# A change to a kernel

A Trainium2 kernel in Tile. Each change is traced through the code before it is run; then its result is given, and at the end why.

## The inputs

From the reference program:

~~~python
D_MODEL = 1024
BATCH = 1
SEQ = 512
DEPTH = 2
N_MIXERS = 2
RMS_EPS = 1e-6
GM_CHUNK = 128
GM_WIDTH = 2 * D_MODEL
GM_GROUPS = 8
GM_GROUP_DIM = GM_WIDTH // GM_GROUPS
RET_QK_DIM = 256
RET_HEADS = D_MODEL // RET_QK_DIM
RET_V_DIM = 2 * D_MODEL // RET_HEADS
RET_CHUNK = 128
ROPE_BASE = 10000.0
D_FF = 4 * D_MODEL
N_A = (DEPTH + 1) // 2
N_B = DEPTH // 2
kernel_name = "hybrid_gmlp_retention_trunk"
_drawn_inputs = setup_inputs
def setup_inputs(seed: int = 0) -> dict:
    key = jax.random.key(seed)
    ks = jax.random.split(key, 16)
    f32 = jnp.float32
    nrm = lambda k, shape, scale: jax.random.normal(k, shape, f32) * scale
    return {
        "x": nrm(ks[0], (BATCH, SEQ, D_MODEL), 1.0),
        "norm_mix_g": 1.0 + nrm(ks[1], (DEPTH, D_MODEL), 0.02),
        "norm_ffn_g": 1.0 + nrm(ks[2], (DEPTH, D_MODEL), 0.02),
        "a_w_in": nrm(ks[3], (N_A, D_MODEL, 2 * GM_WIDTH), D_MODEL ** -0.5),
        "a_b_in": nrm(ks[4], (N_A, 2 * GM_WIDTH), 0.02),
        "a_v_norm_g": 1.0 + nrm(ks[5], (N_A, GM_WIDTH), 0.02),
        "a_w_s": nrm(ks[6], (N_A, GM_GROUPS, GM_CHUNK, GM_CHUNK), GM_CHUNK ** -0.5),
        "a_b_s": 1.0 + nrm(ks[7], (N_A, GM_GROUPS, GM_CHUNK), 0.02),
        "a_w_out": nrm(ks[8], (N_A, GM_WIDTH, D_MODEL), GM_WIDTH ** -0.5),
        "b_w_in": nrm(ks[9], (N_B, D_MODEL, 2 * RET_HEADS * (RET_QK_DIM + RET_V_DIM)), D_MODEL ** -0.5),
        "b_head_norm_g": 1.0 + nrm(ks[10], (N_B, RET_HEADS * RET_V_DIM), 0.02),
        "b_w_out": nrm(ks[11], (N_B, RET_HEADS * RET_V_DIM, D_MODEL), (RET_HEADS * RET_V_DIM) ** -0.5),
        "mlp_w1": nrm(ks[12], (DEPTH, D_MODEL, D_FF), D_MODEL ** -0.5),
        "mlp_w2": nrm(ks[13], (DEPTH, D_FF, D_MODEL), D_FF ** -0.5),
        "final_norm_g": 1.0 + nrm(ks[14], (D_MODEL,), 0.02),
    }
def setup_inputs(seed=0):
    import zlib
    import numpy as np
    out = dict(_drawn_inputs(seed))
    spreads = {}
    factors = {'a_b_in': 2.947,
     'a_v_norm_g': 16.573,
     'a_b_s': 18.127,
     'b_head_norm_g': 147.601,
     'final_norm_g': 23.462,
     'norm_ffn_g': 4.578}
    for name, (base, spread) in spreads.items():
        noise = np.random.default_rng([zlib.crc32(name.encode()), seed]).standard_normal(out[name].shape)
        drawn = base * np.exp(spread * noise) if base else spread * noise
        out[name] = __import__('jax').numpy.asarray(drawn.astype(out[name].dtype))
    for name, factor in factors.items():
        out[name] = (out[name] * factor).astype(out[name].dtype)
    return out
~~~

## The kernel

This version passes the check below. Parts that the changes do not touch are left out, as marked.

~~~python
from contextlib import ExitStack
import numpy as np
import concourse.bass as bass
import concourse.tile as tile
from concourse import mybir
from concourse.masks import make_identity
from concourse._compat import with_exitstack
F32 = mybir.dt.float32
F32R = mybir.dt.float32r
I32 = mybir.dt.int32
AF = mybir.ActivationFunctionType
ALU = mybir.AluOpType
PSUM = bass.MemoryType.PSUM
P = 128
T = 512
D = 1024
KD = D // P
NT = T // P
FF = 4096
GW = 2048
H = 4
DK = 256
DV = 512
EPS = 1e-6
class Raw:
    def __init__(self, src, parts=1, adds=(), over=None):
        self.src, self.parts, self.tile, self.done = src, parts, None, 0
        self.adds, self.over, self.next, self.slot, self.split, self.uses = adds, over, None, None, 0, 0
        self.extra = True
        self.after = 0
        if over is not None:
            over.next = self
    def free(self):
        return self.split >= self.uses and (self.next is None or self.next.free())
class Piece:
    def __init__(self, raw, view, shape, raws=(), make=None, over=None):
        self.raws, self.view, self.shape = [raw, *raws], view, shape
        self.make, self.over = make, over
        self.src = self.hi = self.lo = None
def pieces_f(w, rows, cols):
    out = []
    for c in range(cols[0], cols[1], 256):
        raw = Raw(w[rows[0] : rows[1], c : c + 256].rearrange("(k p) n -> p k n", p=P))
        for i in range(2):
            out.append(Piece(raw, (slice(None), slice(None), slice(i * P, (i + 1) * P)), [P, 8, P]))
    return out
def pieces_t(w, rows, cols, parts=1):
    out = []
    for r in range(rows[0], rows[1], 512):
        raw = Raw(w[r : r + 512, cols[0] : cols[1]].rearrange("(k p) n -> p k n", p=P), parts)
        for i in range(2):
            out.append(Piece(raw, (slice(None), slice(2 * i, 2 * i + 2), slice(None)), [P, 2, 512]))
    return out
def pieces_o(w, rows, cols):
    out = []
    for c in range(cols[0], cols[1], 512):
        raw = Raw(w[rows[0] : rows[1], c : c + 512].rearrange("(k p) n -> p k n", p=P))
        for i in range(2):
            out.append(Piece(raw, (slice(None), slice(None), slice(i * 256, (i + 1) * 256)), [P, 4, 256]))
    return out
@with_exitstack
def trunk(ctx, tc, x, norm_mix_g, norm_ffn_g, a_w_in, a_b_in, a_v_norm_g, a_w_s, a_b_s, a_w_out,
# ... lines 63 to 65 left out
    keep = ctx.enter_context(tc.tile_pool(name="keep", bufs=1))
    wts = ctx.enter_context(tc.tile_pool(name="wts", bufs=3))
    bigp = ctx.enter_context(tc.tile_pool(name="bigp", bufs=17))
    work = ctx.enter_context(tc.tile_pool(name="work", bufs=2))
    psum = ctx.enter_context(tc.tile_pool(name="psum", bufs=6, space=PSUM))
    dram = ctx.enter_context(tc.tile_pool(name="dram", bufs=1, space=bass.MemoryType.DRAM))
    LOOK = 3
    extra = []
    def big(shape, dt, name):
        return bigp.tile(shape, dt, tag="big", name=name)
    def tmp(name, tag, bufs=2):
        return work.tile([P, T], F32, tag=tag, name=name, bufs=bufs)
    def zt(name):
        return tmp(name, "z", 4)
    def acc(name):
        return psum.tile([P, 512], F32, tag="acc", name=name, bufs=6)
    def mis(name):
        return psum.tile([P, 512], F32, tag="mis", name=name, bufs=2)
    def f32(ap):
        return ap.bitcast(F32)
    ident = keep.tile([P, P], F32, name="ident")
    onesr = keep.tile([P, P], F32R, name="onesr")
    rows = keep.tile([P, P], F32, name="rows")
    rows2 = keep.tile([16, P], F32, name="rows2")
    gT = keep.tile([P, 80], F32, name="gT")
    wide = keep.tile([P, D], F32, name="wide")
    rbc, r2bc = wide[:, 0:T], wide[:, T:D]
    r4 = keep.tile([P, NT], F32, name="r4")
    ssqv = keep.tile([P, NT, 4], F32, name="ssqv")
    rs4 = keep.tile([P, NT], F32, name="rs4")
    ssf = keep.tile([P, NT, 2], F32, name="ssf")
    ms0 = keep.tile([P, NT], F32, name="ms0")
    mhalf = keep.tile([P, 2 * NT], F32, name="mhalf")
    mone = keep.tile([P, NT], F32, name="mone")
    r2s = keep.tile([P, 2, NT], F32, name="r2s")
    ssh = keep.tile([P, H, NT], F32, name="ssh")
    msh = keep.tile([P, H, NT], F32, name="msh")
    rh = keep.tile([P, H, NT], F32, name="rh")
    ea = keep.tile([P, NT], F32, name="ea")
    keep.tile([P, 276], F32, name="fill")
    tok = [big([P, NT, 512], F32, f"tok{c}") for c in range(2)]
    hH, hL, hF = [None] * KD, [None] * KD, [None] * KD
    whole = [None, None]
# ... lines 109 to 120 left out
    nc.scalar.activation(ssqv[:, 0, :], mhalf[:, 0:NT], AF.Gelu_apprx_tanh)
    nc.scalar.copy(out=onesr, in_=rows)
    MIX, FFN, VG, HG, BU = 0, 16, 32, 48, 64
    order, steps, raws, pending = [], [], [], []
    may, hold = {"extra": True}, []
    pos = {"raw": 0, "piece": 0, "low": 0, "done": 0}
    def load_part(r):
        s = r.src.shape[1] // r.parts
        i = r.done
        nc.sync.dma_start(out=r.tile[:, i * s : (i + 1) * s, :], in_=r.src[:, i * s : (i + 1) * s, :])
        r.done += 1
    def place(r):
        a, shape, name = raws.index(r), [P] + list(r.src.shape[1:]), f"raw{raws.index(r)}"
        if r.next is not None:
            return big(shape, F32, name)
        used = [x.slot for x in raws[:a] if x.slot is not None and not x.free()]
        if used.count("own") < 2:
            r.slot = "own"
            return wts.tile(shape, F32, tag="raw", name=name, bufs=2)
        for i, t in enumerate(extra if r.extra else ()):
            if i not in used:
                r.slot = i
                return t.rearrange("p (a b) -> p a b", a=shape[1])
        return None
    def load_raws():
        while pos["raw"] < len(raws):
            r = raws[pos["raw"]]
            if pos["done"] < r.after:
                return
            if r.over is not None:
                if r.over.split < r.over.uses:
                    return
                r.tile, r.done = r.over.tile, r.parts
            elif r.tile is None:
                t = place(r)
                if t is None:
                    return
                r.tile = t
            while r.done < r.parts:
                load_part(r)
            if hold is not None:
                hold.append(r)
            else:
                add_up(r)
            pos["raw"] += 1
    def add_up(r):
        for src in r.adds:
            nc.gpsimd.dma_start(out=r.tile, in_=src, accum_op=ALU.add)
    def release():
        nonlocal hold
        held, hold = hold, None
        for r in held:
            add_up(r)
    def prep_tiles(i):
        p = order[i]
        p.hi = wts.tile(p.shape, F32R, tag="wH", name=f"wH{i}", bufs=4)
        p.lo = wts.tile(p.shape, F32R, tag="wL", name=f"wL{i}", bufs=3)
# ... lines 178 to 192 left out
    def lower(low):
        while pos["low"] < min(low, len(order)):
            p = order[pos["low"]]
            nc.vector.tensor_sub(out=p.lo, in0=p.src, in1=f32(p.hi))
            for r in p.raws:
                r.split += 1
            pos["low"] += 1
            load_raws()
    def launch(g):
        if next(g, "end") != "end":
            pending.append(g)
    def advance():
        for g in list(pending):
            if next(g, "end") == "end":
                pending.remove(g)
    def flush():
        while pending:
            advance()
    def refill():
        n = pos["done"]
        prep(n + (LOOK if n >= 4 else 1), n + (LOOK - 1 if n >= 4 else 1))
    def step(fn, *ps):
        for p in ps:
            order.append(p)
            for r in p.raws:
                if r not in raws:
                    r.extra = may["extra"]
                    raws.append(r)
            for r in p.raws:
                r.uses += 1
        steps.append((fn, ps))
    def do(fn):
        step(lambda: fn())
    def mm3(ps, ah, al, bh, bl, start, stop, resumed=False):
        for i, (a, b) in enumerate(((ah, bh), (ah, bl), (al, bh))):
            nc.tensor.matmul(ps, lhsT=a, rhs=b, start=start and i == 0, stop=stop and i == 2, skip_group_check=resumed)
    state = {}
    ready = set()
    of = [None, None]
    def fresh_h(k, gcol, full=False):
        b = k // 4
        if of[b] != gcol:
            of[b] = gcol
            if b == 0:
                hH[4:] = hL[4:] = [None] * 4
            for h, n in ((hH, "hH"), (hL, "hL")):
                t = big([P, 4, T], F32R, f"{n}{4 * b}")
                h[4 * b : 4 * b + 4] = [t[:, i, :] for i in range(4)]
            if full:
                t = whole[b] = big([P, 4, T], F32, f"hF{4 * b}")
                hF[4 * b : 4 * b + 4] = [t[:, i, :] for i in range(4)]
    def turn(ps, k, ns=range(NT)):
        for n in ns:
            nc.tensor.transpose(ps[:, n * P : (n + 1) * P], tok[k // 4][:, n, (k % 4) * P : (k % 4 + 1) * P], ident)
    def chunk(k, ps, gcol):
        fresh_h(k, gcol)
        g = gT[:, gcol + k : gcol + k + 1]
        nc.scalar.activation(hH[k], ps, AF.Copy, scale=g)
        nc.vector.scalar_tensor_tensor(out=hL[k], in0=ps, scalar=g, in1=f32(hH[k]), op0=ALU.mult, op1=ALU.subtract)
    def turned_chunk(k, gcol, bank=mis):
        ps = bank(f"ht{k}")
        turn(ps, k)
        chunk(k, ps, gcol)
    def add_parts(b):
        whole[b] = big([P, 4, T], F32, f"hF{4 * b}")
        for i in range(4):
            nc.vector.tensor_add(out=whole[b][:, i, :], in0=f32(hH[4 * b + i]), in1=f32(hL[4 * b + i]))
    def tsq(n, c):
        nc.scalar.activation(tmp(f"tsq{n}{c}", "sq"), tok[c][:, n, :], AF.Square, accum_out=ssf[:, n, c : c + 1])
    def rsqrt(dst, a, n):
        nc.gpsimd.tensor_tensor(out=dst, in0=a, in1=mhalf[:, 0:n], op=ALU.pow)
    def over_tokens(v):
        return v.unsqueeze(2).broadcast_to([P, NT, P])
    def by_token(v):
        return v.rearrange("p (n j) -> p n j", j=P)
    diag_mask = ident.unsqueeze(1).broadcast_to([P, NT, P])
    def split(src, name, low=nc.vector):
        tag = "uz" if src.shape[1] == T else "small"
        hi, lo = [work.tile(list(src.shape), F32R, tag=tag, name=f"{name}_{i}", bufs=2) for i in range(2)]
        nc.scalar.copy(out=hi, in_=src)
        low.tensor_tensor(out=lo, in0=src, in1=f32(hi), op=ALU.subtract)
        return hi, lo
    def sum_squares():
        a = work.tile([P, NT], F32, tag="ms", name="ms", bufs=2)
        nc.vector.tensor_tensor(out=a, in0=ssf[:, :, 0], in1=ssf[:, :, 1], op=ALU.add)
        nc.vector.tensor_scalar(out=a, in0=a, scalar1=1.0 / D, scalar2=EPS, op0=ALU.mult, op1=ALU.add)
        return a
    def root(dst, power):
        a = sum_squares()
        nc.gpsimd.tensor_tensor(out=dst, in0=a, in1=power[:, 0:NT], op=ALU.pow)
    def spread(src, dst, name):
        d = []
        for part in split(src, f"sp_{name}"):
            dg = work.tile([P, T], F32R, tag="uz", name=f"dg{len(d)}_{name}", bufs=2)
            nc.vector.tensor_tensor(out=by_token(dg), in0=diag_mask, in1=over_tokens(f32(part)), op=ALU.mult)
            d.append(dg)
        yield
        ps = mis(f"bc_{name}")
        nc.tensor.matmul(ps, lhsT=onesr, rhs=d[0], start=True, stop=False)
        nc.tensor.matmul(ps, lhsT=onesr, rhs=d[1], start=False, stop=True)
        nc.scalar.copy(out=dst, in_=ps)
    def norm(name):
        root(r4, mhalf)
        yield
        yield from spread(r4, rbc, name)
    def norm_squares():
        root(r2s[:, 0, :], mone)
        nc.vector.tensor_scalar(out=r2s[:, 1, :], in0=r2s[:, 0, :], scalar1=-1.0, scalar2=0.0, op0=ALU.mult, op1=ALU.add)
    def mm_f(p, ps, bH, bL, ks, last):
        for k in ks:
            mm3(ps, p.hi[:, k, :], p.lo[:, k, :], bH[k], bL[k], k == 0, k == last)
    def mm_o(p, t, ps, bH, bL):
        ts = slice(t * P, (t + 1) * P)
        for k in range(4):
            mm3(ps, p.hi[:, k, ts], p.lo[:, k, ts], bH[:, k, :], bL[:, k, :], k == 0, k == 3)
    def feat(p, bufs, evac, name, behind=None, bank=acc, first=False):
        def run(p):
            ps = bank(name)
            mm_f(p, ps, *bufs(), range(8), 7)
            advance()
            refill()
            if first:
                launch(evac(ps))
            if behind:
                behind()
            if not first:
                launch(evac(ps))
        step(run, p)
    def feat_late(p, q, bufs, evacs, name, between=None, behind=None):
        def run(p, q):
            pa, pb = acc(f"{name}a"), acc(f"{name}b")
            flush()
            for i, (r, ps, ks) in enumerate(((p, pa, range(4)), (q, pb, range(4)), (p, pa, range(4, 8)), (q, pb, range(4, 8)))):
                mm_f(r, ps, *bufs(), ks, 7)
                if i == 0 and between:
                    between()
            advance()
            refill()
            if behind:
                behind()
            launch(evacs[0](pa))
            launch(evacs[1](pb))
        step(run, p, q)
    def tokens(plist, bufs, evac, name, behind=None, last=None, banks=(acc,) * 4):
        accs = {}
        behind = behind or {}
        def one(i):
            def run(p):
                if i == 0:
                    for n in range(NT):
                        accs[n] = banks[n](f"{name}_{n}")
                aH, aL = bufs()
                for n in range(NT):
                    s = slice(n * P, (n + 1) * P)
                    for k in range(2):
                        kk = 2 * i + k
                        mm3(accs[n], aH[kk][:, s], aL[kk][:, s], p.hi[:, k, :], p.lo[:, k, :], kk == 0, kk == 7)
                advance()
                refill()
                if i in behind:
                    behind[i]()
                if i == 3:
                    for n in range(NT):
                        launch(evac(n, accs[n]))
            return run
        for i, p in enumerate(plist[:2] if last else plist):
            step(one(i), p)
        if last:
            step(lambda *ps: last(bufs, accs, evac, *ps), *plist[2:])
    def hs():
        return hH, hL
    def seven(w, row, col, a, dst, name, plan=range(7), behind={}, after={}, last=None, apart=False, scaled=False, swap=False, new=False, auto=True, middle=None, deep=1):
        def part(i, j, b):
            r, c = row + 512 * (deep * i + b), col + 512 * (1 - j if swap else j)
            return w[r : r + 512, c : c + 512].rearrange("(k p) n -> p k n", p=P)
        t1, pl = [], [[] for _ in range(7)]
# ... lines 369 to 375 left out
        t1 = t1[0] if deep == 1 else t1
        parts, banks, top = {}, {}, 4 * deep - 1
        BANK = "acbacda" if apart else "acbacaa"
        FIRST = (0, 1, 2, 5) if apart else (0, 1, 2)
        OUT = [[((0, 0), ALU.add)], [((1, 1), ALU.add)], [((0, 0), ALU.add)], [((0, 1), ALU.subtract)], [((0, 1), ALU.add)],
# ... lines 381 to 385 left out
        due = [q for outs in OUT for q, _ in outs]
        def add_to(m, n, t, op, bank):
            m, n = 2 * m + t, 1 - n if swap else n
            v, sign = dst[n][:, m, :], op == ALU.subtract
            if (m // 2, n) in fresh:
                nc.scalar.activation(v, bank, AF.Copy, scale=-1.0 if sign else 1.0)
            elif scaled:
                nc.vector.scalar_tensor_tensor(out=v, in0=bank, scalar=r2s[:, int(sign), m : m + 1], in1=v, op0=ALU.mult, op1=ALU.add)
            else:
                nc.vector.tensor_tensor(out=v, in0=v, in1=bank, op=op)
        def one(s, i, hook=None):
            then = dict(zip(plan, plan[1:])).get(s) if auto else None
            def run(p):
                bk = BANK[s]
                form(s)
                if i == 0 and s in FIRST:
                    banks[bk] = [acc(f"sm{name}{bk}{t}") for t in range(2)]
                for t in range(2):
                    for k in range(2):
                        kk = 2 * i + k
                        mm3(banks[bk][t], *parts[s](kk, t), p.hi[:, k, :], p.lo[:, k, :], s in FIRST and kk == 0, kk == top, True)
                advance()
                refill()
                if i == 0 and then is not None:
                    form(then)
                if (s, i) in behind:
                    behind[s, i]()
                if hook:
                    hook()
                if 2 * i + 1 == top:
                    for (m, n), op in OUT[s]:
                        for t in range(2):
                            add_to(m, n, t, op, banks[bk][t])
                        due.remove((m, n))
                        if (m, n) not in due:
                            ready.add(("unit", name, m, 1 - n if swap else n))
                        fresh.discard((m, 1 - n if swap else n))
                    if s in after:
                        after[s]()
            return run
        def ending(p, q, hook=None):
            (m, n), op = OUT[plan[-1]][0]
            form(plan[-1])
            for t in range(2):
                bk = banks[BANK[plan[-1]]][t]
                for kk in range(top - 3, top + 1):
                    r = (p, q)[kk // 2 % 2]
                    mm3(bk, *parts[plan[-1]](kk, t), r.hi[:, kk % 2, :], r.lo[:, kk % 2, :], False, kk == top, True)
                if middle:
                    if t == 0:
                        prep(pos["done"] + 2, pos["done"] + 1)
                    middle(t)
                add_to(m, n, t, op, bk)
                last(t)
                if t == 0 and hook:
                    hook()
        def form(s):
            if s not in parts:
                parts[s] = a(s)
        if not auto:
            regs = [lambda hook, s=s, i=i: step(one(s, i, hook), pl[s][i]) for s in plan for i in range(2 * deep)]
            if last:
                regs[-2:] = [lambda hook: step(lambda p, q: ending(p, q, hook), *pl[plan[-1]][-2:])]
            return t1, form, regs
        turns = [lambda s=s: [step(one(s, i), pl[s][i]) for i in range(2)] for s in plan]
        if last:
            turns[-1] = lambda: step(ending, *pl[plan[-1]])
        return t1, form, turns
    lo_t, hi_t = slice(0, T // 2), slice(T // 2, T)
    def half(v):
        return v.rearrange("p (k t) -> p k t", t=T // 2)
    def side_split(sp):
        return lambda k, t: tuple(sp[:, j, k, t * P : (t + 1) * P] for j in range(2))
    def side_acts(src2, name, direct=None, own=False):
        sums = {}
        def block(h, ts, c):
            return src2(h)[:, 2 * c : 2 * c + 2, ts]
        def room(kind, c):
            if not own:
                return half(tmp(f"s{kind}{name}{c}", "uz" if kind == "a" else "sq"))
            if "all" not in sums:
                sums["all"] = big([P, 4, T], F32, f"sa{name}")
            return half(sums["all"][:, c if kind == "a" else 2 + c, :])
        def src(s, c):
            if s in (0, 2, 6):
                return block(*((0, lo_t), None, (1, lo_t), None, None, None, (1, hi_t))[s], c)
            if s == 1:
                sums["s", c] = room("a", c)
                nc.vector.tensor_sub(out=sums["s", c], in0=block(0, hi_t, c), in1=block(1, hi_t, c))
            elif s == 3:
                assert (name, 1) in made
                nc.vector.tensor_sub(out=sums["s", c], in0=sums["s", c], in1=block(0, lo_t, c))
            elif s == 4:
                assert (name, 3) in made
                nc.vector.tensor_add(out=sums["s", c], in0=sums["s", c], in1=block(1, lo_t, c))
            else:
                sums["d", c] = room("d", c)
                nc.vector.tensor_sub(out=sums["d", c], in0=block(0, lo_t, c), in1=block(0, hi_t, c))
                return sums["d", c]
            return sums["s", c]
        def make(s):
            if direct and s in (0, 2, 6):
                return direct(s)
            sp = big([P, 2, 4, T // 2], F32R, f"sp{name}{s}")
            vs = []
            for c in range(2):
                vs.append(src(s, c))
                nc.scalar.copy(out=sp[:, 0, 2 * c : 2 * c + 2, :], in_=vs[c])
            for c in range(2):
                hi, lo = (sp[:, j, 2 * c : 2 * c + 2, :] for j in range(2))
                nc.vector.tensor_sub(out=lo, in0=vs[c], in1=f32(hi))
            made[name, s] = sp
            return side_split(sp)
        return make
    made = {}
    def direct_h(s):
        k0, t0 = {0: (0, 0), 2: (4, 0), 6: (4, 2)}[s]
        return lambda k, t: tuple(v[k0 + k][:, (t0 + t) * P : (t0 + t + 1) * P] for v in (hH, hL))
    def side_h(name):
        return side_acts(lambda h: whole[h], name, direct_h, True)
    def side_a(b, name):
        return side_acts(lambda h: aF[b + h], name)
    class Lazy(dict):
        def __init__(self, name):
            self.name = name
        def __missing__(self, n):
            self[n] = big([P, NT, DV], F32, f"{self.name}{n}")
            return self[n]
    win = a_w_in[0]
    vA, vB = Lazy("v0"), Lazy("v2")
    gu, bx = {}, {}
    def v_raw(j):
        return (vA, vB)[j // 2][j % 2]
    xb = x.rearrange("o (n p) d -> p (o n) d", p=P)
    def load_x(b, h=None):
        s = slice(0, 256) if h is None else slice(h * P, (h + 1) * P)
        nc.sync.dma_start(out=tok[b // 2][:, :, 256 * (b % 2) + s.start : 256 * (b % 2) + s.stop], in_=xb[:, :, b * 256 + s.start : b * 256 + s.stop])
    def load_bias(j):
        assert j != 3 or {("e", 0, n) for n in range(NT)} <= ready
        t = bx[j] = r2bc if j in (0, 3) else tmp(f"bv{j}", "uz")
        nc.sync.dma_start(out=t, in_=a_b_in[0, GW + 512 * j : GW + 512 * (j + 1)].partition_broadcast(P))
    def load_ws():
        bx["ws"] = big([P, 2, 8, P], F32, "ws")
        nc.sync.dma_start(out=bx["ws"][:, 0], in_=a_w_s[0].rearrange("g t s -> t g s"))
    def columns(src, lo, hi):
        n = hi - lo
        ps = mis(f"g_t{lo}")
        nc.tensor.transpose(ps[:, 0:n], src[0:n, :], ident[0:n, 0:n])
        nc.vector.tensor_copy(gT[:, lo:hi], ps[:, 0:n])
# ... lines 535 to 549 left out
    def ws_prep():
        w = bx["ws"]
        for i in range(2):
            ps = mis(f"wst{i}")
            for g in range(4):
                nc.tensor.transpose(ps[:, g * P : (g + 1) * P], w[:, 0, 4 * i + g, :], ident)
            nc.scalar.copy(out=w[:, 1, 4 * i : 4 * i + 4, :], in_=ps.rearrange("p (g t) -> p g t", t=P))
        nc.gpsimd.affine_select(out=w[:, 1], in_=w[:, 1], pattern=[[0, 8], [1, P]], compare_op=ALU.is_ge, fill=0.0, base=0, channel_multiplier=-1)
        ready.add("ws")
        bsh = bx["bs"] = w[:, 0]
        nc.sync.dma_start(out=bsh, in_=a_b_s[0].partition_broadcast(P))
    def evac_part(j, ns):
        for n in ns:
            assert ("unit", "ab"[j // 2], n // 2, j % 2) in ready, (j, n)
            z, v = zt(f"vz{j}_{n}"), v_raw(j)[:, n, :]
            nc.vector.scalar_tensor_tensor(out=v, in0=v, scalar=r4[:, n : n + 1], in1=bx[j], op0=ALU.mult, op1=ALU.add)
            nc.scalar.activation(v, v, AF.Gelu_apprx_tanh)
            nc.scalar.activation(z, v, AF.Square, accum_out=ssqv[:, n, j : j + 1])
            ready.add(("e", j, n))
    def v_stats():
        assert {("e", j, n) for j in range(4) for n in range(NT)} <= ready
        s = work.tile([P, NT], F32, tag="ms", name="ssv", bufs=2)
        a = work.tile([P, NT], F32, tag="ms2", name="msv", bufs=1)
        nc.vector.tensor_reduce(out=s, in_=ssqv, op=ALU.add, axis=mybir.AxisListType.X)
        nc.vector.tensor_scalar(out=a, in0=s, scalar1=1.0 / GW, scalar2=EPS, op0=ALU.mult, op1=ALU.add)
        rsqrt(rs4, a, NT)
        ready.add("stats")
        v_scale(0)
    def v_scale(j):
        assert "stats" in ready
        for n in range(NT):
            v = v_raw(j)[:, n, :]
            nc.scalar.activation(v, v, AF.Copy, scale=rs4[:, n : n + 1])
        ready.add(("vsc", j))
    def evac_u(f):
        def ev(ps):
            j, c = f // 4, f % 4
            if c == 0:
                gu[j] = big([P, 4, T], F32, f"gu{j}")
            while "rbc" not in state:
                yield
            z = zt(f"uz{f}")
            nc.vector.tensor_mul(z, ps, rbc)
            nc.scalar.activation(gu[j][:, c, :], z, AF.Gelu_apprx_tanh, bias=gT[:, BU + f : BU + f + 1])
            ready.add(("gu", f))
        return ev
    def gate(f):
        j, c, g = f // 4, f % 4, f // 2
        ps = mis(f"sg{f}")
        for n in range(NT):
            nc.tensor.matmul(ps[:, n * P : (n + 1) * P], lhsT=v_raw(j)[:, n, c * P : (c + 1) * P], rhs=bx["ws"][:, 1, g, :], start=True, stop=True)
        assert {("gu", f), ("vsc", j), "ws"} <= ready, f
        s = zt(f"sg{f}")
        nc.vector.scalar_tensor_tensor(
            out=s.rearrange("p (n t) -> p n t", t=P),
            in0=ps.rearrange("p (n t) -> p n t", t=P),
            scalar=gT[:, VG + f : VG + f + 1],
            in1=bx["bs"][:, g : g + 1, :].broadcast_to([P, NT, P]),
            op0=ALU.mult,
            op1=ALU.add,
        )
        nc.gpsimd.tensor_tensor(out=gu[j][:, c, :], in0=s, in1=gu[j][:, c, :], op=ALU.mult)
        ready.add(("gy", f))
    late = {}
    LATE = MIX + 8
    def late_chunks(gcol, ns):
        for k in range(4, KD):
            turn(late[k], k, ns)
        for k in range(4, KD):
            chunk(k, late[k], gcol)
        if gcol == LATE:
            whole[1] = big([P, 4, T], F32, "hF4")
            for k in range(4, KD):
                nc.scalar.activation(whole[1][:, k - 4, :], late[k], AF.Copy, scale=gT[:, gcol + k : gcol + k + 1])
    def kept(make):
        got = {}
        def a(s):
            if s not in got:
                got[s] = make(s)
            return got[s]
        return a
    def middle_turn(gcol):
        def middle(t):
            for k in (2 * t, 2 * t + 1):
                turned_chunk(k, gcol, acc if t else mis)
        return middle
    def last_turn(n, others=(2, 3)):
        tsq(n, 1)
        for k in (4, 5) if n % 2 else (6, 7):
            late[k] = (mis if n % 2 else acc)(f"ht{k}")
            turn(late[k], k, others)
    def output(w, src, check, name, gcol):
        makes = [kept(side_acts(lambda h, b=b: src(2 * h + b), f"{name}{b}", None, True)) for b in range(2)]
        def half_of(s, b):
            check(s, b)
            return makes[b](s)
        def a(s):
            got = [half_of(s, b) for b in range(2)]
            return lambda kk, t: got[kk // 4](kk % 4, t)
# ... lines 649 to 669 left out
    def nxt(g, times=1):
        return lambda: [next(g, None) for _ in range(times)]
# ... lines 672 to 674 left out
    def two_chunks(i):
        prep(i + 2)
        for k in (2 * i + 2, 2 * i + 3):
            x_chunk(k)
        if i > 0:
            for n in (2 * i - 2, 2 * i - 1):
                tsq(n, 0)
    def first_chunk(k):
        p = order[0]
        x_chunk(k, [lambda: nc.scalar.copy(out=p.hi[:, k, :], in_=p.raws[0].tile[:, k, :]),
                    lambda: nc.vector.tensor_sub(out=p.lo[:, k, :], in0=p.raws[0].tile[:, k, :], in1=f32(p.hi[:, k, :]))])
    def u0(i):
        def run(p):
            if i == 0:
                for n in range(4):
                    accs0[n] = acc(f"u0_{n}")
            if i in (1, 2):
                two_chunks(i)
            for k in range(2):
                kk = 2 * i + k
                if i == 0 and k == 1:
                    two_chunks(0)
                if i == 3:
                    prep(5 + k)
                    for n in (2 * k, 2 * k + 1):
                        tsq(n, 1)
                wh, wl = p.hi[:, k, :], p.lo[:, k, :]
                for j, (h, w) in enumerate(((hH, wh), (hH, wl), (hL, wh))):
                    if kk == 0 and j == 1:
                        first_chunk(1)
                    for n in range(4):
                        nc.tensor.matmul(accs0[n], lhsT=w[:, n * P : (n + 1) * P], rhs=h[kk], start=kk == 0 and j == 0, stop=kk == 7 and j == 2)
                if i == 2 and k == 0:
                    columns(rows, 16, 80)
            if i == 3:
                next(nrm)
                prep(8)
                next(nrm)
                for n in range(4):
                    launch(evac_u(n)(accs0[n]))
                release()
# ... lines 716 to 719 left out
    def load_ahead():
        extra.extend(big([P, 2048], F32, f"morew{i}") for i in range(2))
        load_raws()
    def rbc_ready():
        next(nrm, None)
        state["rbc"] = True
    PLAN_V = (0, 2, 1, 3, 4, 5, 6)
    PLAN_G = (1, 4, 0, 3, 5, 2, 6)
    side_g = kept(side_h("a"))
    (tA, form_a, prodA), (tB, _, prodB) = [seven(win, 0, GW + 1024 * i, side_g, (vA, vB)[i], "ab"[i], (PLAN_V, PLAN_G)[i], new=True, auto=False) for i in range(2)]
    def reload(c):
        tok[c] = big([P, NT, 512], F32, f"tok{c}")
        nc.sync.dma_start(out=tok[c], in_=xb[:, :, 512 * c : 512 * (c + 1)])
    def gates_ready(s, b):
        assert {("gy", 4 * (2 * h + b) + c) for h in ((0,) if s in (0, 5) else (0, 1)) for c in range(4)} <= ready, (s, b)
    half_y, tY, form_y, prodY = output(a_w_out[0], lambda i: gu[i], gates_ready, "yo", FFN)
    def act_a(word):
        kind, nums = word[0], [int(d, 16) for d in word[1:]]
        return {
# ... lines 739 to 748 left out
            "t": lambda: [reload(c) for c in nums],
            "X": lambda: extra.append(big([P, 2048], F32, f"more{pos['done']}")),
            "x": extra.clear,
        }[kind]
    play("""
        v v(B) u v(f1) +v v v(e001,f3,x) v u(X) u v(f4,b1) v v(b2) v(L) u(f5) v(e101) v v v +w w w w w(e023) w(W) w
        w(b3) w w(e123) w w w w(e201,e301) w(e323) u(e223) u(x,S) u(c1) u(g0,g1,c2) u(g2,t0,g5,g3,c3,g8) u(g6,X) +o
        u(o50,g7,g4) u(ga,o00,g9,gc,o01) o(gb,t1) o o(o51,gd) o(gf) o(o10) o o(ge) o o o o(X,o20,o21) o o(o11,o30)
        o(o31) o o o(o40) o o(o41) o o o o(o60,x) o o o o(o61)
    """, act_a, {"v": [tA], "w": [tB], "o": tY}, u=[lambda hook, f=f: feat(ul[f // 4][f % 4], hs, evac_u(f), f"u{f}", hook, mis if f < 8 else acc) for f in range(4, 16)],
        v=prodA, w=prodB, o=prodY)
    may["extra"] = True
    aF = {}
    def evac_n(l, q, i):
        def ev(ps):
            b = 2 * q + i // 4
            if i % 4 == 0:
                aF[b] = big([P, 4, T], F32, f"aF{l}{q}_{i}")
            a = aF[b][:, i % 4, :]
            nc.scalar.activation(a, ps, AF.Relu)
            nc.scalar.activation(a, a, AF.Square)
            return iter(())
        return ev
    def dense(l, between):
        pl = pieces_f(mlp_w1[l], (0, D), (0, 1024))
        do(lambda: extra.append(big([P, 2048], F32, f"more{l}")))
        feat_late(pl[0], pl[1], hs, (evac_n(l, 0, 0), evac_n(l, 0, 1)), f"up{l}0", between)
        for i in range(2, 8):
            feat(pl[i], hs, evac_n(l, 0, i), f"up{l}0_{i}", norm_squares if i == 2 else None)
        for q in range(2):
            pl = pieces_f(mlp_w1[l], (0, D), (1024 * (q + 1), 1024 * (q + 2)))
            _, form, products = seven(mlp_w2[l], 1024 * q, 0, side_a(2 * q, f"{l}{q}"), tok, f"{l}{q}", scaled=True)
            do(lambda f=form: f(0))
            i = j = 0
            for what in "upupupupupupupu":
                if what == "p":
                    products[j]()
                    j += 1
                else:
                    feat(pl[i], hs, evac_n(l, q + 1, i), f"up{l}{q + 1}_{i}", bank=mis)
                    i += 1
    def dense_end(l, plan3, ahead, hooked, after3, last, more, middle=None):
        pl = pieces_f(mlp_w1[l], (0, D), (3072, 4096))
        hooks2, hooks3 = {}, {}
        _, form2, prod2 = seven(mlp_w2[l], 2048, 0, side_a(4, f"{l}2"), tok, f"{l}2", (0, 1, 2, 3, 5, 4, 6), hooks2, scaled=True)
        t3, form3, prod3 = seven(mlp_w2[l], 3072, 0, side_a(6, f"{l}3"), tok, f"{l}3", plan3, hooks3, after3, last, True, True, middle=middle)
        def forms(x):
            return lambda: [(form2, form3)[int(w[0]) - 2](int(w[1])) for w in x.split()]
        hooks2.update({k: forms(v) for k, v in ahead.items() if k in ((5, 0), (6, 0))})
        hooks3.update({(int(k[0]), int(k[1])): forms(v) for k, v in ahead.items() if isinstance(k, str)})
        for k, v in hooked.items():
            first = hooks3.get(k)
            hooks3[k] = (lambda a=first, b=v: (a(), b())) if first else v
        do(lambda: form2(0))
        i = 0
        left = {"p": list(prod2), "P": list(prod3)}
        for what in "upupuupuupuuppPpPPPPPP":
            if what == "u":
                feat(pl[i], hs, evac_n(l, 3, i), f"up{l}3_{i}", forms(ahead[i]) if i in ahead else None, mis)
                i += 1
                if i == 5:
# ... lines 810 to 817 left out
    QW, KW, VW, GWT = 0, H * DK, 2 * H * DK, 2 * H * DK + H * DV
    POFF = [0, 0, 384, 640]
    tab, qk, vv, pp = {}, {}, {}, {}
    vF, gF = [Lazy("vF0"), Lazy("vF2")], [Lazy("gF0"), Lazy("gF2")]
    stored = {}
    def keep_sums(s):
        stored[s] = dram.tile([P, 2, 4, T // 2], F32, name=f"sums{s}")
        nc.sync.dma_start(out=stored[s], in_=f32(made["v", s]))
    def fetched(s):
        if s in (0, 2, 6):
            return direct_h(s)
        sp = big([P, 2, 4, T // 2], F32R, f"spx{s}")
        nc.gpsimd.dma_start(out=sp, in_=stored[s])
        return side_split(sp)
    def twofold(c, dst, side, name, plan, swap=False):
        return seven(bw, 0, c, side, dst, name, plan, swap=swap, new=True, auto=False)
    sides = [kept(side_h("v")), kept(fetched)]
    tV, form_v, prodV = zip(*[twofold(VW + 1024 * i, vF[i], sides[i], "vw"[i], (PLAN_V, PLAN_G)[i]) for i in range(2)])
    tG, form_g, prodG = zip(*[twofold(GWT + 1024 * i, gF[i], sides[i], "gj"[i], PLAN_G, True) for i in range(2)])
    def load_decay(h):
        tab[h] = tmp(f"dec{h}", "ssq", 1)
        nc.sync.dma_start(out=tab[h], in_=decay[:, h, :])
    def load_trig():
        for i, t in enumerate((rbc, r2bc)):
            nc.sync.dma_start(out=t, in_=trig[:, i, :])
        load_decay(0)
    def more0():
        do(lambda: extra.clear())
        do(load_trig)
# ... lines 847 to 853 left out
    def values(h):
        return vF[h // 2][h % 2]
    def gates(h):
        return gF[h // 2][h % 2]
    def split_v(h, ns):
        if 0 in ns:
            vv[h] = [big([P, NT, DV], F32R, f"vv{n}{h}") for n in "HL"]
        for n in ns:
            hi, lo, v = vv[h][0][:, n, :], vv[h][1][:, n, :], values(h)[:, n, :]
            assert {("unit", "vw"[h // 2], n // 2, h % 2), "r4"} <= ready, (h, n)
            ready.add(("v", h, n))
            r = r2s[:, 0, n : n + 1]
            nc.scalar.activation(hi, v, AF.Copy, scale=r)
            nc.vector.scalar_tensor_tensor(out=lo, in0=v, scalar=r, in1=f32(hi), op0=ALU.mult, op1=ALU.subtract)
    def silu(h, ns):
        for n in ns:
            g = gates(h)[:, n, :]
            assert {("unit", "gj"[h // 2], n // 2, h % 2), "r4"} <= ready, (h, n)
            ready.add(("g", h, n))
            nc.scalar.activation(g, g, AF.Silu, scale=r4[:, n : n + 1])
# ... lines 874 to 892 left out
    def qk_steps(h):
        out = []
        for which in range(2):
            c0 = (QW, KW)[which] + h * DK
            pl = pieces_f(bw, (0, D), (c0, c0 + DK))
            got = []
            def evac(ps, which=which, got=got):
                got.append(ps)
                return rope(h, which, *got) if len(got) == 2 else iter(())
# ... lines 902 to 907 left out
    def scores(h, j):
        assert {("qk", h, 0), ("qk", h, 1)} <= ready
        if j == 0:
            pp[h, 0] = [work.tile([P, T], F32R, tag="uz", name=f"p{i}{h}", bufs=2) for i in "HL"]
        elif (h, 1) not in pp:
# ... lines 913 to 920 left out
        def gen():
            pm = tmp(f"pm{h}{j}", "sq")
            hi, lo = pp[h, j]
            nc.vector.tensor_mul(pm[:, :n], ps[:, :n], tab[h][:, :n])
            nc.scalar.copy(out=hi, in_=pm[:, :n])
            yield
            nc.vector.tensor_sub(out=lo, in0=pm[:, :n], in1=f32(hi))
            ready.add(("p", h, j))
            if {("p", h, i) for i in range(NT)} <= ready and h + 1 < H:
                load_decay(h + 1)
        launch(gen())
    def av(h, n):
# ... lines 933 to 935 left out
        for j in range(n + 1):
            s = slice((n - j) * P, (n - j + 1) * P)
            mm3(ps, pp[h, j][0][:, s], pp[h, j][1][:, s], vhi[:, j, :], vlo[:, j, :], j == 0, j == n)
        def gen():
            y, ss, ms, r = gates(h)[:, n, :], ssh[:, h, n : n + 1], msh[:, h, n : n + 1], rh[:, h, n : n + 1]
            nc.vector.tensor_tensor(out=y, in0=ps, in1=y, op=ALU.mult)
            nc.scalar.activation(tmp(f"sqh{h}{n}", "sq"), ps, AF.Square, accum_out=ss)
            yield
            nc.vector.tensor_scalar(out=ms, in0=ss, scalar1=1.0 / DV, scalar2=ea[:, n : n + 1], op0=ALU.mult, op1=ALU.add)
            rsqrt(r, ms, 1)
            nc.scalar.activation(y, y, AF.Copy, scale=r)
            ready.add(("y", h, n))
        launch(gen())
    def turned(h, c, bank=acc):
        if h not in rF:
            rF[h] = big([P, 4, T], F32, f"ryF{h}")
        assert {("y", h, n) for n in range(NT)} <= ready, h
        ready.add(("t", h, c))
        ps = bank(f"yt{h}{c}")
        for n in range(NT):
            nc.tensor.transpose(ps[:, n * P : (n + 1) * P], gates(h)[:, n, c * P : (c + 1) * P], ident)
        g = gT[:, HG + 4 * h + c : HG + 4 * h + c + 1]
        nc.scalar.activation(rF[h][:, c, :], ps, AF.Copy, scale=g)
        if h < 2 and {("t", h, i) for i in range(4)} <= ready:
            stored["y", h] = dram.tile([P, 4, T], F32, name=f"ys{h}")
            nc.sync.dma_start(out=stored["y", h], in_=rF[h])
    rF = {}
    def fetch_y(h):
        rF[h] = big([P, 4, T], F32, f"ryG{h}")
        nc.sync.dma_start(out=rF[h], in_=stored["y", h])
        ready.add(("f", h))
    def put_away():
        for c in range(2):
            stored["tok", c] = dram.tile([P, NT, 512], F32, name=f"tokd{c}")
            nc.sync.dma_start(out=stored["tok", c], in_=tok[c])
            tok[c] = None
    def bring_back(c):
        tok[c] = big([P, NT, 512], F32, f"tokr{c}")
        nc.sync.dma_start(out=tok[c], in_=stored["tok", c])
    def begin_values():
        extra.clear()
        whole[0] = None
        for k in range(4, KD):
            turn(late[k], k, (0,))
    def token_factors():
        a = sum_squares()
        nc.vector.tensor_scalar(out=ea, in0=a, scalar1=EPS, scalar2=0.0, op0=ALU.mult, op1=ALU.add)
        nc.gpsimd.tensor_tensor(out=r4, in0=a, in1=mhalf[:, 0:NT], op=ALU.pow)
        nc.gpsimd.tensor_tensor(out=r2s[:, 0, :], in0=a, in1=mone, op=ALU.pow)
        ready.add("r4")
    def heads_ready(s, b):
        assert {("t", 2 + b, c) for c in range(4) if s not in (0, 5)} | {("f", b)} <= ready, (s, b)
# ... lines 988 to 1019 left out
    """, act, {"G": tG[:1], "w": tV[1:], "j": tG[1:], "o": tO}, v=prodV[0], g=prodG[0], w=prodV[1], j=prodG[1], o=prodO,
        Q=qs[:1], q=qs[1:])
    may["extra"] = True
    def half_done(n, c):
        xv = tok[c][:, n, :]
        nc.scalar.activation(tmp(f"fsq{c}{n}", "sq"), xv, AF.Square, accum_out=ssf[:, n, c : c + 1])
        nc.vector.tensor_scalar(out=ms0[:, n : n + 1], in0=ssf[:, n, c : c + 1], scalar1=1.0 / D, scalar2=EPS, op0=ALU.mult, op1=ALU.add)
        nc.gpsimd.tensor_tensor(out=xv, in0=xv, in1=wide[:, 512 * c : 512 * (c + 1)], op=ALU.mult)
    fin = {}
    def total(n, c):
        nc.scalar.activation(tmp(f"fsq{c}{n}", "sq"), tok[c][:, n, :], AF.Square, accum_out=ssf[:, n, c : c + 1])
    def root1(n, c):
        a, y = [work.tile([P, 1], F32, tag=f"f{i}", name=f"f{i}_{n}", bufs=2) for i in "ay"]
        nc.vector.scalar_tensor_tensor(out=a, in0=ssf[:, n, c : c + 1], scalar=1.0 / D, in1=ms0[:, n : n + 1], op0=ALU.mult, op1=ALU.add)
        rsqrt(y, a, 1)
        fin[n] = y
    def way_out(n, c):
        for i in (0, 1) if c is None else (c, 1 - c):
            cols, o = slice(512 * i, 512 * (i + 1)), zt(f"out{i}{n}")
            if i == c:
                nc.vector.scalar_tensor_tensor(out=o, in0=tok[i][:, n, :], scalar=fin[n], in1=wide[:, cols], op0=ALU.mult, op1=ALU.mult)
            else:
                nc.scalar.activation(o, tok[i][:, n, :], AF.Copy, scale=fin[n])
            (nc.sync if i == c or c is None else nc.scalar).dma_start(out=out[0, n * P : (n + 1) * P, cols], in_=o)
    def first_out():
        prep(len(order))
        for n in (0, 1):
            total(n, 1)
        for n in (0, 1):
            nc.gpsimd.tensor_tensor(out=tok[1][:, n, :], in0=tok[1][:, n, :], in1=wide[:, 512:D], op=ALU.mult)
        for n in (0, 1):
            root1(n, 1)
        for n in (0, 1):
            way_out(n, None)
    def last_out(t):
        total(2 + t, 0)
        if t == 1:
            way_out(2, 0)
        root1(2 + t, 0)
        if t == 1:
            way_out(3, 0)
    def load_gain():
        nc.sync.dma_start(out=wide, in_=final_norm_g.partition_broadcast(P))
    def more1():
        do(load_gain)
        do(lambda: extra.append(big([P, 2048], F32, "more12")))
# ... lines 1066 to 1075 left out
        raws[0].tile = raws[0].tile or place(raws[0])
# ... lines 1077 to 1087 left out
    def warm_up(n):
        warm = mis("warm")
        for _ in range(n):
            nc.tensor.matmul(warm[:, 0:P], lhsT=ident, rhs=ident, start=True, stop=True)
# ... lines 1092 to 1102 left out
_INS = ["x", "norm_mix_g", "norm_ffn_g", "a_w_in", "a_b_in", "a_v_norm_g", "a_w_s", "a_b_s", "a_w_out",
        "b_w_in", "b_head_norm_g", "b_w_out", "mlp_w1", "mlp_w2", "final_norm_g"]
_OUTS = [((1, T, D), "float32")]
def _tables():
    f = np.float32
    lin = np.arange(DK // 2, dtype=f) * f(1.0 / (DK // 2 - 1))
    lin[-1] = 1.0
    inv = f(1.0) / np.power(10000.0, lin.astype(np.float64)).astype(f)
    ang = (np.arange(T, dtype=f)[:, None] * inv[None, :]).astype(np.float64)
    trig = np.stack([np.cos(ang).T, np.sin(ang).T], axis=1).astype(f)
    lg = np.log((f(1.0) - f(2.0) ** (f(-5.0) - np.arange(H, dtype=f))).astype(f)).astype(np.float64)
    diff = np.arange(T)[None, :] - np.arange(P)[:, None]
    dec = np.where(diff[None] >= 0, np.exp(lg[:, None, None] * np.maximum(diff, 0)[None]), 0.0)
    dec = (dec * DK**-0.5).astype(f).transpose(1, 0, 2)
    return np.ascontiguousarray(trig), np.ascontiguousarray(dec)
def kernel(**inputs):
# ... lines 1119 to 1125 left out
    for name, a in given:
        a = np.ascontiguousarray(a)
        arrays[f"in_{name}_dram"] = a
        args.append(nc.dram_tensor(f"in_{name}_dram", a.shape, mybir.dt.from_np(a.dtype), kind="ExternalInput").ap())
    for i, (shape, dtype) in enumerate(_OUTS):
        dt = mybir.dt.from_np(np.dtype(dtype))
        args.append(nc.dram_tensor(f"out_{i}_dram", shape, dt, kind="ExternalOutput").ap())
# ... lines 1133 to 1135 left out
    got = tuple(r.results[0][f"out_{i}_dram"] for i in range(len(_OUTS)))
    return got[0]
~~~

## The check

Each version is built for the chip and then run in the instruction-level simulator with its race detector on. The run must end, and the outputs must be finite and agree with the reference within bounds. A version can fail by a data race, a semaphore race, a deadlock, NaN or inf, wrong values, a read of memory that it has not written, or a refusal by the build. The simulator fills memory that was never written with NaN and refuses most reads of bytes that still belong to an earlier tile. Tile gives a tile its slot at its first write; tiles of one tag take their slots in the order in which the code first writes them, while other ready work may be reordered; a deadlock over slots is found when the kernel is built.

## Change 1, to the kernel above

~~~diff
--- before.py
+++ after.py
@@ -140,7 +140,7 @@
         for i, t in enumerate(extra if r.extra else ()):
             if i not in used:
                 r.slot = i
-                return t.rearrange("p (a b) -> p a b", a=shape[1])
+                return t[:, 0 : shape[1] * shape[2]].rearrange("p (a b) -> p a b", a=shape[1])
         return None
     def load_raws():
         while pos["raw"] < len(raws):
@@ -455,8 +455,8 @@
     def half(v):
         return v.rearrange("p (k t) -> p k t", t=T // 2)
     def side_split(sp):
-        return lambda k, t: tuple(sp[:, j, k, t * P : (t + 1) * P] for j in range(2))
-    def side_acts(src2, name, direct=None, own=False):
+        return lambda k, t: tuple(sp[:, j, k, slice(0, T // 2) if t is None else slice(t * P, (t + 1) * P)] for j in range(2))
+    def side_acts(src2, name, direct=None, own=False, small=()):
         sums = {}
         def block(h, ts, c):
             return src2(h)[:, 2 * c : 2 * c + 2, ts]
@@ -486,6 +486,14 @@
         def make(s):
             if direct and s in (0, 2, 6):
                 return direct(s)
+            if s in small:
+                zs = [[half(work.tile([P, T], F32R, tag="z", name=f"sz{name}{j}{c}", bufs=4)) for c in range(2)] for j in range(2)]
+                for c in range(2):
+                    v = src(s, c)
+                    nc.scalar.copy(out=zs[0][c], in_=v)
+                    nc.vector.tensor_sub(out=zs[1][c], in0=v, in1=f32(zs[0][c]))
+                made[name, s] = zs
+                return lambda k, t: tuple(z[k // 2][:, k % 2, slice(0, T // 2) if t is None else slice(t * P, (t + 1) * P)] for z in zs)
             sp = big([P, 2, 4, T // 2], F32R, f"sp{name}{s}")
             vs = []
             for c in range(2):
@@ -500,9 +508,9 @@
     made = {}
     def direct_h(s):
         k0, t0 = {0: (0, 0), 2: (4, 0), 6: (4, 2)}[s]
-        return lambda k, t: tuple(v[k0 + k][:, (t0 + t) * P : (t0 + t + 1) * P] for v in (hH, hL))
-    def side_h(name):
-        return side_acts(lambda h: whole[h], name, direct_h, True)
+        return lambda k, t: tuple(v[k0 + k][:, (t0 + (t or 0)) * P : (t0 + (2 if t is None else t + 1)) * P] for v in (hH, hL))
+    def side_h(name, small=()):
+        return side_acts(lambda h: whole[h], name, direct_h, True, small)
     def side_a(b, name):
         return side_acts(lambda h: aF[b + h], name)
     class Lazy(dict):
@@ -769,20 +777,92 @@
             nc.scalar.activation(a, a, AF.Square)
             return iter(())
         return ev
+    def seven_up(w, c0, a, dst, name, hooks):
+        plan = (1, 0, 4, 3, 5, 2, 6)
+        p00, p01, p10, p11 = (w[512 * i : 512 * i + 512, c0 + 256 * j : c0 + 256 * j + 256].rearrange("(k p) n -> p k n", p=P)
+                              for i in range(2) for j in range(2))
+        t1 = Raw(p00, adds=[p01])
+        t2 = Raw(p11, adds=[p11], over=t1)
+        t4 = Raw(p10, adds=[p10], over=t2)
+        pieces = [Piece(r, (slice(None),) * 3, [P, 4, 256]) for r in (Raw(p00), t1, Raw(p10), t2, Raw(p11), Raw(p01, adds=[p11]), t4)]
+        outs = {0: (0, 0), 1: (1, 1), 2: (0, 0), 3: (0, 1), 4: (0, 1), 5: (1, 1), 6: (1, 0)}
+        banks = {}
+        def one(s):
+            def run(p):
+                bk, (m, n) = "acbacaa"[s], outs[s]
+                if s < 3:
+                    banks[bk] = (acc if s == 2 else mis)(f"{name}{bk}")
+                bank = half(banks[bk])
+                for f in range(2):
+                    for k in range(4):
+                        c = slice(f * P, (f + 1) * P)
+                        mm3(bank[:, f, :], p.hi[:, k, c], p.lo[:, k, c], *a(s)(k, None), s < 3 and k == 0, k == 3, True)
+                advance()
+                refill()
+                hooks.pop(s, lambda: None)()
+                v = dst()[:, 2 * n : 2 * n + 2, 256 * m : 256 * m + 256]
+                if s == 6:
+                    nc.scalar.activation(v, bank, AF.Relu)
+                elif s in (0, 1, 3):
+                    nc.scalar.activation(v, bank, AF.Copy, scale=-1.0 if s == 3 else 1.0)
+                else:
+                    nc.vector.tensor_tensor(out=v, in0=v, in1=bank, op=ALU.subtract if s == 5 else ALU.add)
+                    nc.scalar.activation(v, v, AF.Relu)
+                if s not in (0, 1, 3):
+                    nc.scalar.activation(v, v, AF.Square)
+            return run
+        return t1, [lambda s=s: step(one(s), pieces[s]) for s in plan]
     def dense(l, between):
         pl = pieces_f(mlp_w1[l], (0, D), (0, 1024))
-        do(lambda: extra.append(big([P, 2048], F32, f"more{l}")))
         feat_late(pl[0], pl[1], hs, (evac_n(l, 0, 0), evac_n(l, 0, 1)), f"up{l}0", between)
+        side = kept(side_h(f"d{l}", (5,)))
+        ups = (1, 2)
+        runs = {}
+        def block(q, r):
+            def dst():
+                b = 2 * q + r
+                if b not in got:
+                    got[b] = aF[b] = big([P, 4, T], F32, f"aF{l}{q}_{4 * r}")
+                return got[b]
+            runs[q, r] = seven_up(mlp_w1[l], 1024 * q + 512 * r, side, dst, f"up{l}{q}{r}", {})
+        got = {}
+        for q in ups:
+            for r in range(2):
+                block(q, r)
+        sums = {2: lambda: add_parts(0), 3: lambda: add_parts(1), 4: lambda: side(1), 5: lambda: side(3), 6: lambda: side(4), 7: lambda: side(5)}
+        def behind(i):
+            def f():
+                if i == 2:
+                    norm_squares()
+                sums[i]()
+            return f
         for i in range(2, 8):
-            feat(pl[i], hs, evac_n(l, 0, i), f"up{l}0_{i}", norm_squares if i == 2 else None)
+            feat(pl[i], hs, evac_n(l, 0, i), f"up{l}0_{i}", behind(i))
+            if i == 5:
+                raws.append(runs[1, 0][0])
         for q in range(2):
             pl = pieces_f(mlp_w1[l], (0, D), (1024 * (q + 1), 1024 * (q + 2)))
-            _, form, products = seven(mlp_w2[l], 1024 * q, 0, side_a(2 * q, f"{l}{q}"), tok, f"{l}{q}", scaled=True)
+            _, form, products = seven(mlp_w2[l], 1024 * q, 0, side_a(2 * q, f"{l}{q}"), tok, f"{l}{q}", scaled=True, auto=False)
             do(lambda f=form: f(0))
+            if q + 1 in ups:
+                d = list(products)
+                us = runs[q + 1, 0][1] + runs[q + 1, 1][1]
+                for i in range(14):
+                    us[i]()
+                    if i == 3:
+                        raws.append(runs[q + 1, 1][0])
+                    if i == 10 and (q + 2, 0) in runs:
+                        raws.append(runs[q + 2, 0][0])
+                    s = i // 2
+                    d.pop(0)((lambda f=form, s=s: f(s + 1)) if i % 2 == 0 and s < 6 else None)
+                if q == 1:
+                    do(lambda: extra.append(big([P, 2048], F32, f"more{l}")))
+                continue
             i = j = 0
             for what in "upupupupupupupu":
                 if what == "p":
-                    products[j]()
+                    for _ in range(2):
+                        products[2 * j + _]((lambda f=form, s=j: f(s + 1)) if _ == 0 and j < 6 else None)
                     j += 1
                 else:
                     feat(pl[i], hs, evac_n(l, q + 1, i), f"up{l}{q + 1}_{i}", bank=mis)
~~~

### Trace

1. The diff, hunk by hunk.
   - `place`: a lent `extra` tile is sliced to `shape[1] * shape[2]` before the rearrange.
   - `side_split`: `t` may be None, giving columns 0:256.
   - `side_acts`: new `small` sums, kept in four `work` tiles of tag "z".
   - `direct_h`, `side_h`: None for `t`; `small` is passed on.
   - `seven_up`: new seven-product up projection. PSUM banks a and c come from `mis`, b from `acc`. There are three chained raws `t1`, `t2`, `t4`, and the output goes into quarters of an aF tile.
   - `dense`: `extra.append` moves to the end of q = 1. Hooks build `whole` and sums 1, 3, 4, 5. Up blocks q = 1, 2 use `seven_up`, interleaved with 14 down products (`auto=False`).

2. `place`. A new raw has shape [P,4,256], so the slice takes 1024 of 2048 columns and "p (a b)" with a=4 gives b=256. Old raws of 8x256 or 4x512 take all 2048. Both forms match their source; this closes.

3. Views with `t` None. `side_split` gives `sp[:, j, k, 0:256]`, shape [P,256]. `direct_h(6)` has t0=2 and gives columns 256:512; `direct_h(0)` gives 0:256. The output `bank[:, f, :]` of `half(...)` is [P,256]. The shapes agree, and 256 fp32 columns fit in one bank.

4. Small sums. `zs[j][c]` is `half` of a [P,512] tile, so [P,2,256], with k//2 choosing c and k%2 the row. Four tiles use the four z slots. Their sources `sums["d", c]` lie in `sums["all"]`, rows 2 and 3, and are written by `tensor_sub` in `src(5, c)` before the copy. Do the asserts hold? Hooks call side(1), side(3), side(4), side(5) in that order, after `add_parts(0)` and `add_parts(1)`, so (name,1) and (name,3) are in `made`. Each is built once because of `kept`.

5. Algebra. Let a, b be the low-token halves of k-halves 0 and 1, and c, d the high-token halves. The sources are s0: a, s1: c-d, s2: b, s3: c-d-a, s4: c-d-a+b, s5: a-c, s6: d. The weights are s0: p00, s1: p00+p01, s2: p10, s3: p00+p01+p11, s4: p11, s5: p01+p11, s6: all four. Then
   - out(0,0) = M0+M2
   - out(0,1) = (M1+M4)-(M0+M3)
   - out(1,1) = M1-(M0+M3+M5)
   - out(1,0) = M0+M3+M5+M6

   With "acbacaa", bank a gathers M0, M3, M5, M6 and bank c gathers M1, M4. As a formula the scheme is right, provided the evacuations happen in an order that suits it.

6. Evacuation order, run by hand for block (1,0). `plan = (1, 0, 4, 3, 5, 2, 6)` and `v = dst()[:, 2 * n : 2 * n + 2, 256 * m : 256 * m + 256]`.
   - Trip 1, s=1, outs (1,1): ACT Copy writes rows 2:4, columns 256:512. This is the first write of the new `aF[2]` tile.
   - Trip 2, s=0, outs (0,0): Copy writes rows 0:2, columns 0:256.
   - Trip 3, s=4, outs (0,1): s is neither 6 nor in (0, 1, 3), so `nc.vector.tensor_tensor(out=v, in0=v, in1=bank, ...)` reads rows 2:4, columns 0:256.

   Who wrote those bytes? The first two trips cover other quarters. `got[b]` is a fresh `big` tile, made at trip 1 by `dst()`. `evac_n(l, 0, i)` writes only aF 0 and 1. No instruction has written this quarter under this tile.
   - Trip 4, s=3, outs (0,1): Copy with scale -1 is the quarter's plain first write, coming after its consumer. It overwrites the Relu and Square result too.
   - Trip 5, s=5, (1,1): subtracts bank a from trip 1's write. Sound.
   - Trip 6, s=2, (0,0): adds. Sound.
   - Trip 7, s=6, (1,0): Relu directly from the bank. Sound.

   Can scheduling put s=3 before s=4? The code order makes s=3 a writer after a reader of the same v, and `one(4)` is stepped first. Tile keeps the write behind the read. The read of unwritten bytes is met on every schedule.

7. Does an existing guard cover this? In `seven` a `fresh` set decides between Copy and accumulate, which lets PLAN_G place 4 before 3. `seven_up` has no such set; its choice rests on fixed s values. The finding stands.

8. Accumulation bits. `mm3(bank[:, f, :], ..., s < 3 and k == 0, ...)` starts a group for f=0 and again for f=1 in the same 2 KiB bank. The Trainium skill's PSUM page says a first_mm matmul clears the written bits of the whole bank on its quadrants, not only of its columns. After s=1, columns 0:256 of bank c hold M1 with bits clear. At s=4 the f=0, k=0 matmul without start overwrites M1 there instead of adding. Bank a loses M0 at s=3 in the same columns. This is a second fault and gives finite wrong sums, seen only at comparison.

9. PSUM slots. `mis` has 2 banks. First block: c is taken at index 0 and freed after s=4 and its evacuation; a is held to index 6. The second block takes c at index 7 and a at index 8, so the count fits. For `acc`, at us[5] (s=2) the down products hold a, c, b with 2 each, 6 of 6. Is that a deadlock? The remaining b matmuls (d index 5) write an already placed tile, and their weights are prepared ahead by LOOK. As other ready work they can run before us[5] takes its bank. No cycle shows.

10. Big slots in q = 0, of 17: tok 2, hH/hL 4, sp1/sp3/sp4 3, aF 0 to 3 4, the up chain raw 1, the down chain raw 1, the down side split 2; total 17 at the fullest. `whole` and `sums["all"]` have their last readers at side(5), before this. The count is tight but has room by reuse; `prep` and part of `seven` are left out, so order in raw loading cannot be settled fully. No printed line closes a cycle.

11. Raw chain. `t2` is over `t1`, `t4` over `t2`; `load_raws` waits for `r.over.split` to reach uses before `add_up`. The order s1, s3, s6 in the plan suits the chain. `raws.append` of t1 ahead is respected by `if r not in raws`. Accumulating DMAs on the same tile are ordered by Tile's tracking.

12. Weighing. The build has no certain refusal; slot space is its main risk. In the run, the first certain fault is at the third product of block (1,0): VectorE reads a quarter of `aF[2]` that holds never-written or an earlier tile's bytes. The cleared bits of step 8 and the overwrite by s=3 would give wrong values later, only at comparison. The forecast is a refused read of unwritten data.

Verdict before the run: it reads memory that it has not written, or goes out of bounds (chance of passing: 3 in 100).

### Result

The version deadlocked.

~~~text
DeadlockException: Deadlock detected!
Tile up010b_2833 (needed by I-2834, InstMatmult from kernel.py::228) is waiting for a slot of tag 'acc' of pool 'psum' (bufs=6); all of that tag's slots are held by sm00a0_2588, sm00a1_2589, sm00b0_2806, sm00b1_2807, sm00c0_2699, sm00c1_2700.
Tile raw54_2965 (needed by I-2966, InstDMACopy from kernel.py::130) is waiting for a slot of tag 'raw' of pool 'wts' (bufs=2); all of that tag's slots are held by raw52_2801, raw53_2824.
If the tiles on a line above must be live at the same time, raise bufs= for their tag or give some of them another tag.
  line 1213, in kernel: with _tile.TileContext(nc) as tc:
~~~

## Trying a fix

`up010b` is bank b of `seven_up` block (1,0), taken from `acc` in its sixth product, s = 2. Its name carries `up010`; the six holders are the first down product's banks. There `sm00a0/1` live through s = 6, `sm00c0/1` through s = 4, and `sm00b0/1` open in d[4] and close in d[5]. The loop puts us[5] between those two, so six banks are held and a seventh is asked for. Step 9 counted this and relied on d[5] passing it; the build shows it does not. `raw54` likely queues behind. The line is `(acc if s == 2 else mis)`. Bank b needs a slot outside `acc`: in `mis`, c is free after us[2]. Steps 6 and 8 name two further faults in the same function, mended too.

~~~diff
--- before.py
+++ after.py
@@ -792,10 +792,10 @@
                 bk, (m, n) = "acbacaa"[s], outs[s]
                 if s < 3:
-                    banks[bk] = (acc if s == 2 else mis)(f"{name}{bk}")
+                    banks[bk] = mis(f"{name}{bk}")
                 bank = half(banks[bk])
                 for f in range(2):
                     for k in range(4):
                         c = slice(f * P, (f + 1) * P)
-                        mm3(bank[:, f, :], p.hi[:, k, c], p.lo[:, k, c], *a(s)(k, None), s < 3 and k == 0, k == 3, True)
+                        mm3(bank[:, f, :], p.hi[:, k, c], p.lo[:, k, c], *a(s)(k, None), s < 3 and f == 0 and k == 0, k == 3, True)
                 advance()
                 refill()
@@ -804,10 +804,10 @@
                 if s == 6:
                     nc.scalar.activation(v, bank, AF.Relu)
-                elif s in (0, 1, 3):
-                    nc.scalar.activation(v, bank, AF.Copy, scale=-1.0 if s == 3 else 1.0)
+                elif s in (0, 1, 4):
+                    nc.scalar.activation(v, bank, AF.Copy)
                 else:
-                    nc.vector.tensor_tensor(out=v, in0=v, in1=bank, op=ALU.subtract if s == 5 else ALU.add)
+                    nc.vector.tensor_tensor(out=v, in0=v, in1=bank, op=ALU.subtract if s in (3, 5) else ALU.add)
                     nc.scalar.activation(v, v, AF.Relu)
-                if s not in (0, 1, 3):
+                if s not in (0, 1, 4):
                     nc.scalar.activation(v, v, AF.Square)
             return run
~~~

Banks a and c fill `mis` until us[2]; b then takes c's slot and leaves before us[7], so two slots suffice and `acc` keeps six. Product 4 now writes its quarter and product 3 subtracts, then applies Relu and Square. One start per bank leaves columns 256:512 clear, so their first matmul overwrites. The remaining risk is the 17 `big` slots: the raw chain queued ahead for q = 2 fills them exactly near us[7], and left-out loading lines could add one. Chance of passing: 66 in 100.

The patched version passed the check.

The run confirms that the patched version builds and passes; it was not run on a chip. The six holders named by the message are banks a, b and c of the first down block, which serve several of its seven products. The pass also shows that the 17 `big` slots are enough; the try's exact count of them rests on loading lines that are left out. The patch cures the fault and keeps the seven-product scheme. Bank b gives up its place outside `mis`, so the next block's bank c may have to wait for b's evacuation. The hunks for the single start and for the order of products 4 and 3 ran only together with it, so neither is proven alone.

## Why change 1 failed

A PSUM tile that finds every slot of its tag held can be placed only after a release that does not itself wait behind the tile's first matmul. Otherwise the tile waits for the release and the release waits for the tile, and the build refuses the kernel. Before the change, the up steps beside the down products used `feat(..., bank=mis)`: they took nothing from `acc`, and each closed its bank within its own step.

On a chip. The build stops while the instructions are being ordered, so no program exists and nothing reaches a chip.

The trace in hindsight. Step 9 went wrong. It counted "6 of 6" at `us[5]`, then closed with "As other ready work they can run before us[5] takes its bank". That was assumed, and the build refused it. Which edge keeps `d[5]`, the second half of the down product s = 2, back is not named by the message.

Step 12 put the unwritten read first and called slot space only a risk, although a build deadlock is met before any run.

Step 6 survives the code: s = 4 reads the (0, 1) quarter before s = 3 writes it. Step 8 also stands by the Trainium skill's page on PSUM. The failing build never reached either fault. The patched version mends both, and its pass does not show what each would have done alone.

To carry over. When a new product with its own PSUM bank is interleaved with one that already fills the tag, list the holders at each first write and check that one of them is released by work that does not wait behind that write. If the release comes later in code order, show that everything it needs can run first; that it may be reordered is not enough.
